# Where the output phase brings in the ScalarE square-root table: the head of the output phase and the per-row sum of squares

A Trainium2 kernel in Tile, reviewed for correctness before it was run.

## The reference

~~~python
import jax, jax.numpy as jnp
from jax import lax
import numpy as np
D_MODEL = 1024
BATCH = 1
SEQ = 1024
DEPTH = 1
N_META = 16
CHUNK = 128
META_PAD = CHUNK - N_META
RET_HEADS = 4
RET_DK = 128
RET_DV = 256
ATT_HEADS = 8
ATT_GROUPS = 2
ATT_HD = 128
WINDOW = 128
ROPE_THETA = 10000.0
EPS = 1e-6
NEG_INF = -1e30
RET_QK = RET_HEADS * RET_DK
RET_V = RET_HEADS * RET_DV
ATT_Q = ATT_HEADS * ATT_HD
ATT_KV = ATT_GROUPS * ATT_HD
IN_SPLIT = (RET_QK, RET_QK, RET_V, RET_V, ATT_Q, ATT_KV, ATT_KV, ATT_Q, D_MODEL, D_MODEL)
D_IN = 2 * RET_QK + 2 * RET_V + 2 * ATT_Q + 2 * ATT_KV + 2 * D_MODEL
kernel_name = "hybrid_retention_swa_encoder_block"
def _rms_norm(x, w):
    xf = x.astype(jnp.float32)
    y = xf * lax.rsqrt(jnp.mean(xf * xf, axis=-1, keepdims=True) + EPS)
    return (y * w.astype(jnp.float32)).astype(x.dtype)
def _split_in(z):
    parts = []
    start = 0
    for size in IN_SPLIT:
        parts.append(z[..., start:start + size])
        start += size
    return parts
def _rotary(t, pos):
    d = t.shape[-1]
    half = d // 2
    inv = ROPE_THETA ** (-jnp.arange(half, dtype=jnp.float32) * 2.0 / d)
    ang = pos[:, None] * inv[None, :]
    cos = jnp.cos(ang)[None, :, None, :]
    sin = jnp.sin(ang)[None, :, None, :]
    tf = t.astype(jnp.float32)
    t1, t2 = tf[..., :half], tf[..., half:]
    return jnp.concatenate([t1 * cos - t2 * sin, t2 * cos + t1 * sin], axis=-1)
def _pad_front(t):
    return jnp.pad(t, ((0, 0), (META_PAD, 0)) + ((0, 0),) * (t.ndim - 2))
def _retention_direction(q, k, v, log_gamma, strict):
    B, L, H, DK = q.shape
    DV = v.shape[-1]
    nc = L // CHUNK
    q = q.reshape(B, nc, CHUNK, H, DK)
    k = k.reshape(B, nc, CHUNK, H, DK)
    v = v.reshape(B, nc, CHUNK, H, DV)
    idx = jnp.arange(CHUNK, dtype=jnp.float32)
    rel = idx[:, None] - idx[None, :]
    vis = (rel > 0) if strict else (rel >= 0)
    decay = jnp.where(vis[None], jnp.exp(jnp.where(vis, rel, 0.0)[None] * log_gamma[:, None, None]), 0.0)
    s = jnp.einsum("bnihd,bnjhd->bnhij", q, k) * decay[None, None]
    inner = jnp.einsum("bnhij,bnjhv->bnihv", s, v)
    k_decay = jnp.exp((CHUNK - 1 - idx)[:, None] * log_gamma[None, :])
    kv = jnp.einsum("bnjhd,bnjhv->bnhdv", k * k_decay[None, None, :, :, None], v)
    chunk_decay = jnp.exp(CHUNK * log_gamma)[None, :, None, None]
    def step(state, kv_c):
        return chunk_decay * state + kv_c, state
    _, s_prev = lax.scan(step, jnp.zeros((B, H, DK, DV), jnp.float32), jnp.moveaxis(kv, 1, 0))
    s_prev = jnp.moveaxis(s_prev, 0, 1)
    q_decay = jnp.exp((idx + 1.0)[:, None] * log_gamma[None, :])
    cross = jnp.einsum("bnihd,bnhdv->bnihv", q * q_decay[None, None, :, :, None], s_prev)
    return (inner + cross).reshape(B, L, H, DV)
def _bidirectional_retention(q, k, v, log_gamma_f, log_gamma_b):
    fwd = _retention_direction(q, k, v, log_gamma_f, False)
    flip = lambda t: jnp.flip(t, axis=1)
    bwd = flip(_retention_direction(flip(q), flip(k), flip(v), log_gamma_b, True))
    return fwd + bwd
def _windowed_sink_attention(q, k, v, sink):
    B, Lp, H, hd = q.shape
    G = k.shape[2]
    R = H // G
    nb = Lp // CHUNK
    qb = q.reshape(B, nb, CHUNK, G, R, hd)
    def band(t):
        tp = jnp.pad(t, ((0, 0), (CHUNK, CHUNK), (0, 0), (0, 0))).reshape(B, nb + 2, CHUNK, G, hd)
        return jnp.concatenate([tp[:, :-2], tp[:, 1:-1], tp[:, 2:]], axis=2)
    kb, vb = band(k), band(v)
    km, vm = k[:, META_PAD:CHUNK], v[:, META_PAD:CHUNK]
    qpos = jnp.arange(Lp).reshape(nb, CHUNK)
    kpos = (jnp.arange(nb)[:, None] - 1) * CHUNK + jnp.arange(3 * CHUNK)[None, :]
    kp = kpos[:, None, :]
    ok = (jnp.abs(qpos[:, :, None] - kp) <= WINDOW) & (kp >= CHUNK) & (kp < Lp)
    scale = ATT_HD ** -0.5
    s_band = jnp.einsum("bnqgrd,bnkgd->bngrqk", qb, kb) * scale
    s_band = jnp.where(ok[None, :, None, None], s_band, NEG_INF)
    s_meta = jnp.einsum("bnqgrd,bmgd->bngrqm", qb, km) * scale
    s = jnp.concatenate([s_band, s_meta], axis=-1)
    sink_l = sink.astype(jnp.float32).reshape(G, R)[None, None, :, :, None, None]
    m = jnp.maximum(jnp.max(s, axis=-1, keepdims=True), sink_l)
    p = jnp.exp(s - m)
    p = p / (jnp.sum(p, axis=-1, keepdims=True) + jnp.exp(sink_l - m))
    o = (jnp.einsum("bngrqk,bnkgd->bnqgrd", p[..., :3 * CHUNK], vb)
         + jnp.einsum("bngrqm,bmgd->bnqgrd", p[..., 3 * CHUNK:], vm))
    return o.reshape(B, Lp, H, hd)
def _hybrid_layer(h, pre_w, w_in, dec_f, dec_b, ret_nw, w_rb, sink, w_ab, w_o, post_w):
    B, T, _ = h.shape
    u = _rms_norm(h, pre_w)
    z = u @ w_in
    rq, rk, rv, rg, aq, ak, av, ag, gr, ga = _split_in(z)
    pos = jnp.arange(T, dtype=jnp.float32)
    rq = _pad_front(_rotary(rq.reshape(B, T, RET_HEADS, RET_DK), pos))
    rk = _pad_front(_rotary(rk.reshape(B, T, RET_HEADS, RET_DK), pos) * (RET_DK ** -0.5))
    rv = _pad_front(rv.reshape(B, T, RET_HEADS, RET_DV).astype(jnp.float32))
    lg_f = jax.nn.log_sigmoid(dec_f.astype(jnp.float32))
    lg_b = jax.nn.log_sigmoid(dec_b.astype(jnp.float32))
    o_r = _bidirectional_retention(rq, rk, rv, lg_f, lg_b)[:, META_PAD:]
    mu = jnp.mean(o_r, axis=-1, keepdims=True)
    var = jnp.mean(jnp.square(o_r - mu), axis=-1, keepdims=True)
    o_r = ((o_r - mu) * lax.rsqrt(var + EPS)).reshape(B, T, RET_V)
    o_r = o_r * ret_nw.astype(jnp.float32) * jax.nn.silu(rg.astype(jnp.float32))
    y_r = o_r.astype(h.dtype) @ w_rb
    aq = _pad_front(_rotary(aq.reshape(B, T, ATT_HEADS, ATT_HD), pos))
    ak = _pad_front(_rotary(ak.reshape(B, T, ATT_GROUPS, ATT_HD), pos))
    av = _pad_front(av.reshape(B, T, ATT_GROUPS, ATT_HD).astype(jnp.float32))
    o_a = _windowed_sink_attention(aq, ak, av, sink)[:, META_PAD:].reshape(B, T, ATT_Q)
    o_a = o_a * jax.nn.silu(ag.astype(jnp.float32))
    y_a = o_a.astype(h.dtype) @ w_ab
    mix = jax.nn.sigmoid(gr) * y_r + jax.nn.sigmoid(ga) * y_a
    out = mix @ w_o
    return h + _rms_norm(out, post_w)
def setup_inputs(seed: int = 0) -> dict:
    key = jax.random.key(seed)
    ks = jax.random.split(key, 12)
    f32 = jnp.float32
    nrm = jax.random.normal
    base_decay = jnp.log(2.0 ** (5.0 + jnp.arange(RET_HEADS, dtype=f32)) - 1.0)
    return {
        "x": nrm(ks[0], (BATCH, SEQ, D_MODEL), f32),
        "meta_tokens": nrm(ks[1], (N_META, D_MODEL), f32),
        "pre_norm_w": 1.0 + 0.02 * nrm(ks[2], (DEPTH, D_MODEL), f32),
        "w_in": nrm(ks[3], (DEPTH, D_MODEL, D_IN), f32) * D_MODEL ** -0.5,
        "ret_decay_fwd": base_decay[None] + 0.1 * nrm(ks[4], (DEPTH, RET_HEADS), f32),
        "ret_decay_bwd": base_decay[None] + 0.1 * nrm(ks[5], (DEPTH, RET_HEADS), f32),
        "ret_norm_w": 1.0 + 0.02 * nrm(ks[6], (DEPTH, RET_V), f32),
        "w_ret_branch": nrm(ks[7], (DEPTH, RET_V, D_MODEL), f32) * RET_V ** -0.5,
        "attn_sink": 0.5 * nrm(ks[8], (DEPTH, ATT_HEADS), f32),
        "w_attn_branch": nrm(ks[9], (DEPTH, ATT_Q, D_MODEL), f32) * ATT_Q ** -0.5,
        "w_out": nrm(ks[10], (DEPTH, D_MODEL, D_MODEL), f32) * D_MODEL ** -0.5,
        "post_norm_w": 1.0 + 0.02 * nrm(ks[11], (DEPTH, D_MODEL), f32),
    }
def reference(x, meta_tokens, pre_norm_w, w_in, ret_decay_fwd, ret_decay_bwd, ret_norm_w,
              w_ret_branch, attn_sink, w_attn_branch, w_out, post_norm_w):
    B = x.shape[0]
    meta = jnp.broadcast_to(meta_tokens.astype(x.dtype)[None], (B, N_META, x.shape[-1]))
    h = jnp.concatenate([meta, x], axis=1)
    for layer in range(DEPTH):
        h = _hybrid_layer(h, pre_norm_w[layer], w_in[layer], ret_decay_fwd[layer], ret_decay_bwd[layer],
                          ret_norm_w[layer], w_ret_branch[layer], attn_sink[layer], w_attn_branch[layer],
                          w_out[layer], post_norm_w[layer])
    return h[:, N_META:]
_drawn_inputs = setup_inputs
def setup_inputs(seed=0):
    import zlib
    import numpy as np
    out = dict(_drawn_inputs(seed))
    spreads = {}
    factors = {}
    for name, (base, spread) in spreads.items():
        noise = np.random.default_rng([zlib.crc32(name.encode()), seed]).standard_normal(out[name].shape)
        drawn = base * np.exp(spread * noise) if base else spread * noise
        out[name] = __import__('jax').numpy.asarray(drawn.astype(out[name].dtype))
    for name, factor in factors.items():
        out[name] = (out[name] * factor).astype(out[name].dtype)
    return out
~~~

## The kernel before

This version passed the check below.

Parts that the change does not touch are left out, as marked.

~~~python
from contextlib import ExitStack
import concourse.bass as bass
import concourse.tile as tile
from concourse import mybir
from concourse._compat import with_exitstack
F32 = mybir.dt.float32
R = mybir.dt.float32r
AF = mybir.ActivationFunctionType
ALU = mybir.AluOpType
D = 1024
SEQ = 1024
NM = 16
T = NM + SEQ
P = 128
KT = D // P
NB = SEQ // P
NH = 4
EPS = 1e-6
SCALE = 128 ** -0.5
PIECES = [(0, 272), (272, 528), (528, 784), (784, 1040)]
HALVES = [(16, 528), (528, 1040)]
MW = 416
LEFT = 48
FILL = (5, 4, 5, 9, 8, 4, 5, 4, 5, 4, 5, 4, 5, 4, 5, 4, 5, 8, 5, 5, 8, 4, 5, 4, 5, 4, 5, 4, 5, 4, 6)
AHEAD = 36
BETWEEN = 3, 4
PRE = {u: (2, 3) if u > 5 else (2,) for u in range(2, 14)}
U_QK, U_V, U_G = 0, 4, 8
U_AK, U_AV, U_AQ, U_AG = 12, 13, 14, 18
U_GR, U_GA = 22, 26
# ... lines 31 to 33 left out
def block_kernel(ctx: ExitStack, tc: tile.TileContext, x0, xT, x, meta, w_in, w_rb, w_ab, w_out, post_w,
                 rope, tab, out):
    nc = tc.nc
    PSUM = bass.MemoryType.PSUM
    keep = ctx.enter_context(tc.tile_pool(name="keep", bufs=1))
    edge = ctx.enter_context(tc.tile_pool(name="edge", bufs=1, side="right"))
    w_stack = ExitStack()
    wp = w_stack.enter_context(tc.tile_pool(name="wp", bufs=1, side="right"))
    ps = ctx.enter_context(tc.tile_pool(name="ps", bufs=1, reuse_waits="tile", space=PSUM))
    dram = ctx.enter_context(tc.tile_pool(name="dram", bufs=1, space=bass.MemoryType.DRAM))
    banks = {"pj": 3, "p1": 2, "p2": 2, "p3": 1}
    def bank(tag, name):
        return ps.tile([P, 512], F32, tag=tag, bufs=banks[tag], name=name)
    pj, p1, p2, p3 = ((lambda name, tag=tag: bank(tag, name)) for tag in banks)
    oTr_d = dram.tile([KT, P, SEQ], F32, tag="oTr", name="oTr_d")
    oTa_d = dram.tile([KT, P, SEQ], F32, tag="oTa", name="oTa_d")
    rows_d = dram.tile([T], F32, tag="rows", name="rows_d")
    mx_d = dram.tile([KT, P, SEQ], F32, tag="mx", name="mx_d")
    tg_d = dram.tile([2 * KT, P, SEQ], F32, tag="tg", name="tg_d")
    e_d = {(u, p): dram.tile([P, 512], F32, tag=f"e{u}{p}", name=f"e{u}_{p}") for u in PRE for p in PRE[u]}
    xs_d = [dram.tile([4, P, 2, 512], F32, tag=f"xs{i}", name=f"xs{i}") for i in range(2)]
    pre_d = {n: [dram.tile([P, 4, 512], F32, tag=f"pre{n}{s}", name=f"pre{n}{s}") for s in range(2)]
# ... lines 56 to 72 left out
    vec = keep.tile([P, 2 * KT], F32, name="vec")
    nsink = edge.tile([P, 24], F32, name="nsink")[:, 0:4]
    dtab = keep.tile([P, 28], F32, name="dtab")
    rcol = keep.tile([P, 9], F32, name="rcol")
    rbc = keep.tile([P, T], F32, name="rbc")
    rnw = keep.tile([P, KT], F32, name="rnw")
    mhalf = keep.tile([P, 40], F32, name="mhalf")
    nc.vector.memset(mhalf, -0.5)
    def fetch_w(src, u):
        raw = [keep.tile([P, 4, 256], F32, tag="wr", bufs=2, name=f"wr{u}_{s}") for s in range(2)]
# ... lines 83 to 86 left out
    def w_views(u, name, second=True):
        t = wp.tile([P, 2176], R, tag="wb" if second else "wa", bufs=2, name=name)
# ... lines 89 to 98 left out
    def halves_w(u):
        hi, lo = [], []
        def split(t, act):
            h, l = w_views(u, f"w{u}_{len(hi)}", bool(hi))
            t = w_raw(t, h)
            if act:
# ... lines 105 to 116 left out
    big = [keep.tile([P, KT, LEFT + T], R, name=f"big{s}") for s in range(2)]
# ... lines 118 to 127 left out
    xm = wp.tile([P, KT, 32 + NM], R, tag="xm", bufs=1, name="xm")
# ... lines 129 to 135 left out
    def projT(w, c, name, mt=None, behind=None):
# ... lines 137 to 148 left out
        for k in range(KT):
            with follow(*behind()) if behind and k == KT // 2 else ExitStack():
                mm3(t[0:b - a, 0:256], xh[k][:, a:b], xl[k][:, a:b], wh(k, 0, 256), wl(k, 0, 256), k == 0, k == KT - 1)
        return t
    ra_stack = ExitStack()
    ra = ra_stack.enter_context(tc.tile_pool(name="ra", bufs=1, reuse_waits="tile"))
    ident = ra.tile([P, P], F32, name="ident")
    cr = ra.tile([P, T], F32, name="cr")
    sr = ra.tile([P, T], F32, name="sr")
    held = []
    BEHIND = ()
    def rope_late(t, a, b, o, nm):
        n = b - a
        m = ra.tile([P, 512], F32, tag="m", bufs=4, name=f"m_{nm}")
# ... lines 163 to 172 left out
    def rope_evac(t, a, b, o, nm):
        n = b - a
        m1, m2 = (ra.tile([P, 512], F32, tag="m", bufs=4, name=f"m{i}_{nm}") for i in (1, 2))
        nc.vector.tensor_tensor(m1[:, 0:n], t[:, 0:n], cr[:, a:b], ALU.mult)
        nc.vector.tensor_tensor(m2[64:128, 0:n], t[0:64, 0:n], sr[0:64, a:b], ALU.mult)
        rot = nc.vector.tensor_tensor(m2[0:64, 0:n], t[64:128, 0:n], sr[64:128, a:b], ALU.mult).ins
        nc.gpsimd.tensor_tensor(o[:, 0:n], m1[:, 0:n], m2[:, 0:n], ALU.add)
        return rot
    ra.tile([P, 48], F32, name="space_d")
    DT = ra.tile([P, NH, P], F32, tag="dt", bufs=1, name="DT")
    tabt = ra.tile([P, MW], F32, tag="tb", bufs=1, name="tabt")
    warm = ra.tile([P, 1], F32, name="warm")
    lg = ra.tile([P, 8], F32, name="lg")
    sumsq, ms, r2 = (ra.tile([P, 9], F32, name=n) for n in ("sumsq", "ms", "r2"))
    qd = ra.tile([P, 2 * NH, NB], F32, name="qd")
    kdr = ra.tile([P, 2 * NH, 9], F32, name="kdr")
    ra.tile([P, 8], F32, name="space_ra")
    nc.vector.memset(warm, 0.0)
    def exponentials(dect):
        v = nc.vector
# ... lines 193 to 218 left out
    def decay_table(hs):
        for h in hs:
            t = ra.tile([P, 3 * P], F32, tag="rw", bufs=1, name=f"dd{h}")[:, 0:P]
# ... lines 222 to 225 left out
    def kp_tile(name, dt=F32):
        return ra.tile([P, 4 * 272 + NM], dt, tag="kp", bufs=2, name=name)
    def kr_tile(name):
        return kp_tile(name)[:, 0:4 * 272].rearrange("p (i e) -> p i e", i=4)
    def evac_qk0(*pieces):
# ... lines 231 to 233 left out
        for i in pieces:
# ... lines 235 to 237 left out
            else:
                o = ra.tile([P, 512], F32, tag="q", bufs=6, name=f"qr0_{i}")
# ... lines 240 to 242 left out
    with tc.tile_pool(name="setup", bufs=1, reuse_waits="tile") as st:
        neg, na, e, e2, s_, ss, acc = (st.tile([P, 8], F32, name=n) for n in (
            "neg", "na", "e", "e2", "s_", "ss", "acc"))
        ecst, ex = (st.tile([P, 32], F32, name=n)[:, 0:28] for n in ("ecst", "ex"))
        head = st.tile([P, 40 + T], F32, name="head")
        dect, idx = head[:, 16:24], head[:, 24:29]
        xr = [head[:, 40:]] + [st.tile([P, T], F32, tag="xr", bufs=KT - 1, name=f"xr{k}") for k in range(1, KT)]
        wt = [], []
        raws = []
        for i in range(2):
            raws.append(keep.tile([P, 4, 256], F32, tag="wr", bufs=2, name=f"wr0_{i}"))
# ... lines 254 to 266 left out
        nc.scalar.dma_start(head[:, 0:568], x0[:, 0:568])
        nc.scalar.activation(warm, warm, AF.Exp)
        w0_part(0, 1)()
        nc.sync.dma_start(head[:, 568:], x0[:, 568:])
# ... lines 271 to 296 left out
        for k in range(KT):
# ... lines 298 to 300 left out
            for a, b in parts:
                high = nc.scalar.activation(xh[k][:, a:b], t[:, a:b], AF.Copy, scale=nw).ins
                with tc.issue_after(done) if done is not None and k > 2 else ExitStack():
                    low = nc.vector.scalar_tensor_tensor(xl[k][:, a:b], t[:, a:b], nw,
                                                         xh[k][:, a:b].bitcast(F32), op0=ALU.mult,
# ... lines 306 to 327 left out
        for c in range(9):
            a, b = cols(c)
            t = st.tile([P, D if c < 6 else T], F32, tag="xn" if c < 6 else "xr", bufs=6 if c < 6 else KT - 1,
# ... lines 331 to 339 left out
        vmeta0 = ra.tile([P, 272], F32, tag="ak", bufs=2, name="vmeta0")[0:NM, 0:256]
        first = [projT(wv0, 0, "pv0_0", vmeta0), projT(wv0, 1, "pv0_1"), projT(wv0, 2, "pv0_2")]
    ra.tile([P, 16], F32, name="space_q")
# ... lines 343 to 356 left out
    def load_mask():
        mask.append(ra.tile([P, MW], F32, tag="tb", bufs=1, name="mask"))
# ... lines 359 to 377 left out
    va = va_stack.enter_context(tc.tile_pool(name="va", bufs=1, reuse_waits="tile"))
    vah = va.tile([P, NB, 256], R, name="vah")
    vm = va.tile([P, 256], R, name="vm")
    vmt = va.tile([NM, 256], F32, name="vmt")
# ... lines 382 to 385 left out
    rp = r_stack.enter_context(tc.tile_pool(name="rp", bufs=1, reuse_waits="tile"))
    rp.tile([P, 48], F32, name="space_v")
    def space(name, n):
        if name not in spaces:
            spaces.append(name)
            rp.tile([P, n], F32, name=name)
    spaces = []
    def gen_qk(h):
# ... lines 394 to 400 left out
        for i, (a, b) in enumerate(HALVES):
            t = yield from proj(w, 0, a, b, f"pq{h}_{i}")
            o = ra.tile([P, 512], F32, tag="q", bufs=6, name=f"qr{h}_{i}")
# ... lines 404 to 407 left out
    def retention(h, fill, begin=lambda: None):
# ... lines 409 to 413 left out
        vmeta = ra.tile([P, 272], F32, tag="ak", bufs=2, name=f"vmeta{h}")[0:NM, 0:256] if h else None
# ... lines 415 to 425 left out
        def stage1(c):
            n = NM if c == 0 else P
            pv = first.pop(0) if first else projT(wv, c, f"pv{h}_{c}", vmeta)
            if c:
                vh = rp.tile([P, 256], R, tag="vh", bufs=4, name=f"vh{h}_{c}")
                vl = rp.tile([P, 256], R, tag="vl", bufs=4, name=f"vl{h}_{c}")
# ... lines 432 to 434 left out
            else:
# ... lines 436 to 438 left out
                dve_lo(vm[64:64 + n], pv, vm[0:n])
            tr = (p2 if h and c < 2 else p1)(f"tr{h}_{c}")
            nc.tensor.transpose(tr[0:n, 0:P], ksl(c), ident)
            if c > 0:
                nc.tensor.matmul(tr[:, P:2 * P], ksl(c), qs(q, c), start=True, stop=True)
            kd = {}
            for d in ("f", "b"):
                if d == "f" and c > 7 or d == "b" and c < 2:
                    continue
                sc = kd_(h, c, n) if d == "f" else kd_(NH + h, c, n)
# ... lines 449 to 457 left out
                a = rp.tile([P, P], R, tag="kh" + d, bufs=2, name=f"kh{d}{h}_{c}")
                b = rp.tile([P, P], R, tag="kl" + d, bufs=2, name=f"kl{d}{h}_{c}")
# ... lines 460 to 463 left out
            if c > 0:
                sd = rp.tile([P, P], F32, tag="sd", bufs=3, name=f"sd{h}_{c}")
                a = rp.tile([P, P], R, tag="sh", bufs=3, name=f"sh{h}_{c}")
                b = rp.tile([P, P], R, tag="sl", bufs=3, name=f"sl{h}_{c}")
# ... lines 468 to 472 left out
        def split_state(sr_, nm):
            space("space_S", 48)
            a = rp.tile([P, 256], R, tag="Sh", bufs=2, name=f"Sh{nm}")
            b = rp.tile([P, 256], R, tag="Sl", bufs=2, name=f"Sl{nm}")
# ... lines 477 to 479 left out
        def stage2(c):
# ... lines 481 to 491 left out
            if "f" in kd:
# ... lines 493 to 496 left out
                new = rp.tile([P, 256], F32, tag="S", bufs=2, name=f"Sf{h}_{c}")
# ... lines 498 to 510 left out
        kvb = [None] + [rp.tile([P, 256], F32, tag="kvb", bufs=NB - 1, name=f"kvb{h}_{c}") for c in range(1, NB)]
        op = [rp.tile([P, 256], F32, tag="op", bufs=NB, name=f"op{h}_{c}") for c in range(NB)]
        for i in range(2):
            qh.append(rp.tile([P, 512], R, tag="qh", bufs=2, name=f"qh{h}_{i}"))
            ql.append(rp.tile([P, 512], R, tag="ql", bufs=2, name=f"ql{h}_{i}"))
            pool_hi(qh[i], q[i])
            dve_lo(ql[i], q[i], qh[i])
        for c in range(9):
            if 0 < c < 8:
                stage1(c + 1)
            if c == 1:
                while pend:
                    pend.pop(0)()
            if h == 0 and c == 4:
                pins.extend((state["v"], state["vl"], state["S"]))
            if h == NH - 1 and c == 1:
                pre_fetch(6)
            if h == NH - 1 and c == 2:
                with tc.issue_after(state["vl"]):
                    pre_sums(6)
            if h == NH - 1 and c in (4, 6):
                fill(KT)
            if h == NH - 1 and 1 < c < 6:
                with tc.issue_after(state["vl"]):
                    turn_factors(*PIECES[c - 2])
            if h < NH - 1 and c == 4:
                with tc.issue_after(state["vl"]):
                    decay_table((h + 1,))
                if h == NH - 2:
                    load_mask()
            if h == 1 and c == 2:
                row_factors()
            stage2(c)
        ost = [None]
        def finish(c):
# ... lines 546 to 550 left out
            if c % 2 == 0:
                ost[0] = rp.tile([P, 2, 256], F32, tag="ost", bufs=2, name=f"ost{h}_{c}")
# ... lines 553 to 559 left out
        for c in range(NB, 0, -1):
            o = op[c - 1]
            if c > 1:
                nxt = kvb[c - 1]
                if c < NB:
                    nxt = rp.tile([P, 256], F32, tag="S", bufs=2, name=f"Sb{h}_{c}")
# ... lines 566 to 573 left out
            bs = rp.tile([P, 6], F32, tag="bs", bufs=2, name=f"bs{h}_{c}")
            mv = rp.tile([P, 2], F32, tag="mv", bufs=2, name=f"mv{h}_{c}")
            rs = rp.tile([P, 1], F32, tag="rs", bufs=2, name=f"rs{h}_{c}")
# ... lines 577 to 609 left out
    def split_q(hp, e_, i, js=(0, 1)):
        for j in js:
            at = hp // 2, 2 * i + j
            o = aq[hp][e_, i][:, 256 * j:256 * j + 256].rearrange("p (t q) -> p t q", q=32)
            if at not in aqs:
                aqs[at] = [aw.tile([P, 1024], R, tag=f"aq{t}", bufs=3, name=f"aq{t}{at[0]}_{at[1]}") for t in "hl"], set()
# ... lines 616 to 633 left out
    def gen_aq(hp, i, es=(0, 1)):
# ... lines 635 to 639 left out
        for e_ in es:
            t = yield from proj(wq[hp], P * e_, a, b, f"paq{hp}_{i}{e_}")
            o = ra.tile([P, 512], F32, tag="q", bufs=6, name=f"aq{hp}_{i}{e_}")
# ... lines 643 to 670 left out
    def gen_ak(g, pieces_=range(4)):
        if not wak:
            wak.append(load_w(w_in, U_AK))
        for i in pieces_:
            a, b = PIECES[i]
            t = yield from proj(wak[0], P * g, a, b, f"pak{g}_{i}")
            o = rotated_k[g, i] = ra.tile([P, 272], F32, tag="ak", bufs=2, name=f"akr{g}_{i}")
            (rope_evac if (g, i) == (1, 2) else rope_late)(t, a, b, o, f"ak{g}_{i}")
            if not g and i:
                keys(g, i - 1)
            yield
# ... lines 682 to 685 left out
    SUMS = ("T1", (0, 0), (0, 1), (0, 0)), ("T3", (0, 1), (1, 1), (0, 1)), ("T2", (1, 1), (1, 1), (0, 0)), (
        "T4", (1, 0), (1, 0), (1, 1))
    def sum_fetch(q):
        k, c = q // 2, slice(256 * (q % 2), 256 * (q % 2) + 256)
        for i in range(2):
            xsum[i] = t = ap.tile([P, 2, 256], F32, tag="xs", bufs=2, name=f"xs{i}{q}")
# ... lines 692 to 723 left out
    def pre_fetch(u, spare=False):
        n = P * len(PRE[u])
        if spare:
            t = wp.tile([P, 2176], R, tag="wa", bufs=2, name=f"we{u}").bitcast(F32)
            raw = [t[:, 1024 * j:1024 * j + 1024].rearrange("p (k e) -> p k e", k=4) for j in range(2)]
        else:
            raw = [keep.tile([P, 4, 256], F32, tag="wr", bufs=2, name=f"we{u}_{j}") for j in range(len(PRE[u]))]
# ... lines 731 to 733 left out
    def pre_sums(u, only=range(3)):
        raw, n = fetched_w[u], P * len(PRE[u])
        t = raw[-1]
        if n > P:
# ... lines 738 to 744 left out
    def pre_parts(u):
        t, n = fetched_w.pop(u)[-1], P * len(PRE[u])
        h, l = (v[:, 0, :, 0:n] for v in w_views(U_AQ, f"we{u}"))
        nc.scalar.copy(h, t[:, :, 0:n])
        dve_lo(l, t[:, :, 0:n], h)
        parts[u] = h, l
    def gen_pre(u):
# ... lines 752 to 757 left out
        for p in PRE[u]:
# ... lines 759 to 765 left out
            o = ra.tile([P, 512], F32, tag="m", bufs=4, name=f"e{u}_{p}")
# ... lines 767 to 808 left out
    val = [ra.tile([P, 512], R, tag="q", bufs=6, name=f"val{b}") for b in range(NB // 2)]
# ... lines 810 to 843 left out
    B = {n: [big[s][:, 4 * i:4 * i + 4, LEFT + half[j].start:LEFT + half[j].stop] for s in range(2)]
         for n, i, j in (("B11", 0, 0), ("T1", 0, 1), ("B21", 1, 0), ("B22", 1, 1))}
    PROD = {1: ("A11", "B11"), 2: ("A12", "B21"), 3: ("S4", "B22"), 4: ("A22", "T4"), 5: ("S1", "T1"),
# ... lines 847 to 849 left out
    def right(n, s, k):
        if n == "T4" and k == 3:
            return margins[s], lambda t: t.rearrange("p (a c) -> p a c", a=KT)
        return B[n][s][:, k], lambda t: t
    POST = {2: (0, 0), 7: (1, 1), 3: (0, 1), 4: (1, 0)}
    final = "o", 3, 4
    sub, mul, add = ALU.subtract, ALU.mult, ALU.add
    def stage(name, j=0, dt=F32):
        return (yp if j else lp).tile([P, 512], dt, tag=f"sg{int(j)}", bufs=8 if j else 7, name=name)
    def gtile(name):
        return gp.tile([P, 512], F32, tag="g", bufs=6, name=name)
# ... lines 861 to 864 left out
    class Phase:
# ... lines 866 to 876 left out
        def raw_tile(self, u, j):
            t = (lp if u % 2 else keep).tile([P, 4, 256], F32, tag="wr", bufs=2, name=f"wr{self.nm}{u}_{j}")
            self.raw[u, j] = t
            return t
        def split(self, u, p, src):
            h, l = (lp.tile([P, 4, P], R, tag=t, bufs=LEAD, name=f"{t}{self.nm}{u}_{p}") for t in ("lh", "ll"))
# ... lines 883 to 885 left out
        def prepare(self, u, p):
            if self.cur is not None and u // 2 != self.cur:
                self.raw = {}
            self.cur = u // 2
# ... lines 890 to 893 left out
            for q in (p, made):
                if self.fetch and q in POST and u not in self.early:
                    self.fetch(u, *POST[q])
            if made:
# ... lines 898 to 901 left out
            elif p == 7:
                t = lp.tile([P, 4, P], F32, tag="st", bufs=3, name=f"st{self.nm}{u}S3")
                g(t, self.block(u, "A11"), self.block(u, "A21"), sub)
                self.split(u, 7, t)
            elif p == 5:
                t = self.s[u] = lp.tile([P, 4, P], F32, tag="st", bufs=3, name=f"st{self.nm}{u}S")
# ... lines 908 to 917 left out
            elif u in self.early:
                t = lp.tile([P, 4, P], F32, tag="st", bufs=3, name=f"st{self.nm}{u}S4")
# ... lines 920 to 925 left out
        def product(self, u, p):
# ... lines 927 to 937 left out
            for k in range(4):
                (bh, as_), (bl, _) = (right(PROD[p][1], s, k) for s in range(2))
                mm3(as_(t), h[:, k], l[:, k], bh, bl, new and k == 0, k == 3, True)
            self.combine(u, p, st)
        def last_product(self, u, p):
# ... lines 943 to 958 left out
        def combine(self, u, p, st):
            def new(tag):
                return (lp if tag == "c1" else yp).tile([P, 512], F32, tag=tag, bufs=2, name=f"{tag}{self.nm}{u}")
# ... lines 962 to 970 left out
            if p == 1:
                copy("c1")
                e = self.e.pop((u, 2), None)
                if e is not None:
                    nc.vector.tensor_tensor(st["c1"], st["c1"], e, add)
                    self.post(u, 0, 0, st["c1"])
            elif p == 6 and (u, 3) in self.e:
                st["u2"] = new("u2")
                plus(st["u2"], self.e.pop((u, 3)), "X")
# ... lines 980 to 983 left out
            elif p == 6:
# ... lines 985 to 990 left out
                if early:
                    plus(st["u2"], st["u2"], "V")
                    done("V")
                    self.post(u, 0, 1, plus(st["u2"], st["u2"], "Y"))
            elif p == 7 and not apart:
                copy("u3")
                if (self.nm, u) == final[:2]:
                    done("X")
            elif p == 3 and (self.nm, u) == final[:2]:
                self.post(u, 0, 1, plus(st["u2"], st["u2"], "V"))
                done("V")
            elif p == 3 and not early:
                self.post(u, 0, 1, plus(new("c5") if apart else st["u2"], st["u2"], "Y"))
                done("Y")
            elif p == 4 and apart:
                self.post(u, 1, 0, plus(st["u2"], st["u2"], "W"))
                done("W")
            elif p == 4:
                self.post(u, 1, 0, st["X"][0], new("c5"))
                done("X")
            if "u3" in st and "Y" in st and "c22" not in st:
                st["c22"] = plus(new("c5") if (self.nm, u) == final[:2] else st["u3"], st["u3"], "Y")
                self.post(u, 1, 1, st["c22"])
                if early or 3 in self.pre.get(u, ()) or (self.nm, u) == final[:2]:
                    done("Y")
    LEAD = 6
    ORDER = (1, 5, 6, 2, 7, 3, 4)
# ... lines 1018 to 1035 left out
    def refill(nm, src):
# ... lines 1037 to 1047 left out
        def each(at, n, *fs):
            for k in range(4):
                at.setdefault(n + k if len(fs) > 1 else n + k // 2, []).extend([lambda f=f, k=k: f(k) for f in fs])
        def got(n):
            return lambda: get_pre(n)
# ... lines 1053 to 1087 left out
    def run(phases):
        jobs = [(ph, u, p) for ph, _ in phases for u, p in ph.seq]
        hooks, i = {}, 0
        for ph, src in phases:
            i += len(ph.seq)
            if src:
                for j, f in refill(ph.nm, src).items():
                    hooks.setdefault(i + j, []).extend(f)
        for u in (0, 1):
            hooks.setdefault(len(jobs) - len(ph_o.seq) - 11, []).insert(u, lambda u=u: ph_o.block(u, "A11"))
        for k, at in enumerate((16, 27, 46, 58)):
            hooks[at] = [lambda k=k: pre_load(k, act_src(w_out))]
            for i in range(4):
                hooks[at + 4 + 2 * i] = [lambda k=k, i=i: pre_split(k, i, near[0])]
        n = 0
        for i, (ph, u, p) in enumerate(jobs):
            while n < min(i + LEAD, len(jobs)):
                q, u_, p_ = jobs[n]
                q.prepare(u_, p_)
                n += 1
            yield
            ph.product(u, p)
            for f in hooks.get(i, ()):
                f()
    def w_loader(src, u0=None):
        def load(t, u, j):
            nc.sync.dma_start(t, src[u0[u] if u0 else u, :, 4 * j:4 * j + 4, :])
        return load
    def act_src(d):
        def src(o, k, j):
            nc.sync.dma_start(o, d[k, :, 512 * j:512 * j + 512])
        return src
    late, fetched = [], {}
    def z_fetch(u, i, j):
        if u < 8:
            d = (oTr_d if u < 4 else oTa_d)[2 * (u % 4) + i, :, 512 * j:512 * j + 512]
            v = gtile(f"v{u}{i}{j}")
            nc.sync.dma_start(v, d)
            fetched[u, i, j] = v, d
    def z_post(u, i, j, o, to=None):
        s = slice(512 * j, 512 * j + 512)
        to = o if to is None else to
        nc.vector.tensor_tensor(to, o, rbc[:, half[j]], mul)
        while late:
            late.pop()()
        if u >= 8:
            nc.scalar.activation(to, to, AF.Tanh, scale=0.5)
            nc.sync.dma_start(tg_d[2 * (u - 8) + i, :, s], to)
            return
        if u in (0, 1):
            z_fetch(u, i, j)
        v, d = fetched.pop((u, i, j))
        nc.scalar.activation(to, to, AF.Silu)
        def gated():
            nc.vector.tensor_tensor(to, to, v, mul)
            nc.sync.dma_start(d, to)
        late.append(gated)
    def kept(br, u, j):
        return br and j and u > 1
    def y_fetch(br):
        def fetch(u, i, j):
            s = slice(512 * j, 512 * j + 512)
            g = gtile(f"tg{br}_{u}{i}{j}")
            nc.sync.dma_start(g, tg_d[KT * br + 2 * u + i, :, s])
            m = None
            if kept(br, u, j):
                m = gtile(f"mr{u}{i}{j}")
                nc.sync.dma_start(m, mx_d[2 * u + i, :, s])
            fetched[br, u, i, j] = g, m
        return fetch
    def y_post(br):
        def post(u, i, j, o, to=None):
            s = slice(512 * j, 512 * j + 512)
            to = o if to is None else to
            g, m = fetched.pop((br, u, i, j))
            nc.vector.scalar_tensor_tensor(to, g, 1.0, o, op0=ALU.add, op1=ALU.mult)
            d = mx_d[2 * u + i, :, s]
            if m is not None:
                for b in range(2):
                    if (b, 1) not in ph_o.raw:
                        ph_o.raw_tile(b, 1)
                    v = slice(256 * b, 256 * b + 256)
                    nc.vector.tensor_tensor(ph_o.raw[b, 1][:, 2 * (u - 2) + i, :], to[:, v], m[:, v], ALU.add)
            elif br:
                nc.gpsimd.dma_start(d, to, accum_op=ALU.add)
            else:
                nc.sync.dma_start(d, to)
        return post
    pw = rbc[:, 0:D]
    rows, xres, scaled = {}, {}, []
    def o_head():
        nc.sync.dma_start(pw, post_w.partition_broadcast(P))
        nc.vector.tensor_scalar(pw, pw, 0.5, None, op0=mul)
        nc.scalar.activation(warm, warm, AF.Sqrt)
    def o_load(t, u, j):
        asked[:] = [nc.sync.dma_start(
            t, mx_d[4 * j:4 * j + 4, :, 256 * (u ^ 2):256 * (u ^ 2) + 256].rearrange("k p t -> p k t")).ins]
    def o_post(u, i, j, o, to=None):
        if not rows:
            o_head()
        r = 2 * (u ^ 2) + i
        s = slice(512 * j, 512 * j + 512)
        if r not in rows:
            rows[r] = (gp.tile([P, 3], F32, tag="ms2", bufs=4, name=f"ms2_{r}"), [], [])
            if u == 3:
                xres[i] = (lp if i else keep).tile([P, 4, 256], F32, tag="wr", bufs=2, name=f"xres{i}")
                xres[i] = xres[i].rearrange("p a b -> p (a b)")
                nc.sync.dma_start(xres[i], x[P * r:P * r + P])
        m2, parts, _ = rows[r]
        square(r, m2, j, o)
        to = o if to is None else to
        if u == 3:
            if not i:
                nc.vector.tensor_tensor(to, o, pw[:, s], mul)
            o = xres[i]
        parts.append((s, to, o))
        if len(parts) == 2:
            o_out(r)
    def square(r, m2, c, o):
        m1 = rows[r][2]
        jk = gtile(f"jk{r}_{c}")
        nc.scalar.activation(jk[:, 0:o.shape[1]], o, AF.Square, scale=0.5 / D ** 0.5, accum_out=m2[:, c:c + 1])
        if not m1:
            m1.append(gp.tile([P, 1], F32, tag="ms1", bufs=4, name=f"ms1_{r}"))
            nc.vector.tensor_scalar(m1[0], m2[:, c:c + 1], EPS, None, op0=ALU.add)
        elif r == 2 or (r, c) == (3, 2):
            nc.scalar.activation(m1[0], m2[:, c:c + 1], AF.Sqrt, bias=m1[0])
            nc.vector.reciprocal(m1[0], m1[0])
        else:
            nc.vector.tensor_tensor(m1[0], m2[:, c:c + 1], m1[0], ALU.add)
    def o_out(r):
        m2, parts, (m1,) = rows[r]
        if r not in (2, 3):
            nc.gpsimd.tensor_tensor(m1, m1, mhalf[:, 0:1], ALU.pow)
        for s, to, o in parts:
            if r in (2, 3):
                nc.vector.scalar_tensor_tensor(to, to, m1, o[:, s], op0=ALU.mult, op1=ALU.add)
                nc.sync.dma_start(out[P * r:P * r + P, s], to)
                continue
            nc.vector.scalar_tensor_tensor(to, o, m1, pw[:, s], op0=ALU.mult, op1=ALU.mult)
            nc.gpsimd.dma_start(out[P * r:P * r + P, s], to, accum_op=ALU.add)
    def o_tail(o, a):
        m2, parts, _ = rows[3]
        s = slice(a, a + 256)
        square(3, m2, 2 * (a // 256), o[:, s])
        if not a:
            scaled.append(gtile("scaled"))
        nc.vector.tensor_tensor(scaled[0][:, s], o[:, s], pw[:, s], mul)
        if a:
            parts.insert(0, (slice(0, 512), scaled[0], xres[1]))
            o_out(3)
        else:
            for c, t, _ in parts:
                nc.gpsimd.tensor_tensor(t, t, pw[:, c], mul)
    seq = [(u, p) for p in (1, 7, 5, 6, 2, 3, 4) for u in (0, 1)]
    seq += [(2, 1), (2, 5), (3, 1), (2, 6), (3, 5), (2, 2), (2, 7), (3, 6), (2, 4), (2, 3), (3, 2), (3, 3), (3, 7),
            (3, 4)]
    ph_o = Phase("o", seq, o_load, o_post, apart=(0, 1))
    steps = run([(Phase("z", sequence(16, (1, 3, 2, 5, 6, 7, 4)), w_loader(w_in, gates), z_post, z_fetch,
                        early=(0, 1), pre=PRE),
                  act_src(oTr_d)),
                 (Phase("r", sequence(4), w_loader(w_rb), y_post(0), y_fetch(0)), act_src(oTa_d)),
                 (Phase("a", sequence(4), w_loader(w_ab), y_post(1), y_fetch(1)), act_src(w_out)),
                 (ph_o, None)])
    a_stack = ExitStack()
    aw = w_stack.enter_context(tc.tile_pool(name="aw", bufs=1, reuse_waits="tile", side="right"))
    ap = a_stack.enter_context(tc.tile_pool(name="ap", bufs=1, reuse_waits="tile"))
    ap.tile([P, 48], F32, name="space_p")
    raw = [wp.tile([P, 384], F32, tag="xm", bufs=1, name="raw0"), ra.tile([P, 3 * P], F32, tag="rw", bufs=1, name="raw1")]
    mix = ra.tile([P, 4, P], R, tag="dt", bufs=1, name="mix")
    weights = [None] * 4
    MAIN, LAST, MARK = (1, 386, 32, 432), (305, 690, 336, 736), (338, 691, 0, 368)
    HALF = ((273, 354), (626, 707)), ((0, 96), (368, 464))
    def lay_weights():
        for i in range(4):
            n, zero = ((707, ((305, 338), (354, 386))), (737, ((16, 31), (336, 368), (384, 432))))[i % 2]
            weights[i] = ap.tile([P, n], F32, name=f"p{i}")
            for a, b in zero:
                nc.vector.memset(weights[i][:, a:b], 0.0)
        ap.tile([P, 32], F32, name="space_t")
    def mixed(k):
        g, n, y = chunks[k]
        c = slice(P * g, P * g + P)
        to_, low = mix.bitcast(F32), vmt
        if not n:
            r = 0 if y else 65
            for s, t in enumerate((vm[0:NM].bitcast(F32), low)):
                nc.sync.dma_start(to_[r:r + NM, 2 * y + s], t[:, c])
        b = n - 1 if y else n + 1
        if 0 <= b < NB:
            to, of = (slice(32, 96), slice(64, 128)) if y else (slice(0, 64), slice(0, 64))
            for s, t in enumerate((vah[:, b], low_value(b))):
                nc.sync.dma_start(to_[to, 2 * y + s], t[of, c].bitcast(F32))
    chunks = [(g, n, y) for g in range(2) for n in range(NB) for y in range(2)]
    def attention():
        oa = [None]
        st1, st2 = {}, {}
        def window(n, x_):
            left = P - 32 * x_
            if n == 0:
                wid = 176 + 32 * x_
                return 0, wid, mask[0][:, 304 - wid:304], NM, 0, LAST[x_] - wid
            wid = left + P + NM if n == NB - 1 else 304
            start = NM + 272 * ((n - 1) // 2) + P * ((n - 1) % 2) + P - left
            own, m = (left, left + P) if n % 2 else (left + NM, left)
            return start, wid, mask[0][:, 0:wid], own, m, MAIN[x_]
        def stage1(g, n, y):
            kh, kl = kT[g]
            ends = g and (n, y) >= (NB - 1, 0)
            nm_ = aw.tile([P, 2], F32, tag="nm", bufs=3, name=f"nm{g}_{n}{y}")
            den = aw.tile([P, 2], F32, tag="den", bufs=3, name=f"den{g}_{n}{y}")
            pp = weights[2 * (n % 2) + y]
            for hp in (2 * g, 2 * g + 1):
                for e_ in range(2):
                    if (g, n // 2) not in aqs or (hp, e_) not in aqs[g, n // 2][1]:
# ... lines 1303 to 1338 left out
            full = [(n, own)]
            if not y and n:
                full.insert(0, (n - 1, (1, 354)))
            if y and n < NB - 1:
                full.append((n + 1, (240, 608)))
            rows = 16 if (n, y) in ((0, 1), (NB - 1, 0)) else 96 if y else 81
            half = [MARK[2 * y + side] if rows == 16 else HALF[y][side][0] for side in range(2)]
            st1[g, n, y] = (full, rows, half)
        def stage2(g, n, y):
            full, rows, half = st1.pop((g, n, y))
            pp = weights[2 * (n % 2) + y]
            t1 = p1(f"pt1_{g}_{n}{y}")
# ... lines 1351 to 1354 left out
            for side, c in enumerate(half):
                latest[:] = [nc.tensor.transpose(t2[0:rows, P * side:P * side + P], pp[:, c:c + rows], ident).ins]
            w = 256 * len(full)
            ah, al = (ap.tile([P, 512], R, tag=f"pa{t}", bufs=1, name=f"pa{t}{g}_{n}{y}")[:, 0:w] for t in "hl")
            bh_, bl_ = (ap.tile([P, 256], R, tag=f"pb{t}", bufs=1, name=f"pb{t}{g}_{n}{y}")[0:rows] for t in "hl")
            nc.scalar.copy(ah, t1[:, 0:w])
            last["hi"] = nc.scalar.copy(bh_, t2[0:rows, 0:256]).ins
            dve_lo(al, t1[:, 0:w], ah)
            last["lo"] = dve_lo(bl_, t2[0:rows, 0:256], bh_)
            st2[g, n, y] = ([(b, ah[:, 256 * j:256 * j + 256], al[:, 256 * j:256 * j + 256])
                             for j, (b, _) in enumerate(full)], rows, bh_, bl_)
        def stage3(g, n, y):
            full, rows, bh_, bl_ = st2.pop((g, n, y))
            c = slice(P * g, P * g + P)
            po = p3(f"po{g}_{n}{y}")
            for j, (b, h_, l_) in enumerate(full):
                mm3(po[:, 0:256], vah[:, b, c], low_value(b)[:, c], h_, l_, j == 0, False)
            a = 0 if rows == 81 else 2
            mm3(po[:, 0:256], mix[0:rows, a], mix[0:rows, a + 1], bh_, bl_, False, True)
            if not y:
                oa[0] = ap.tile([P, 4, P], F32, tag="oa", bufs=2, name=f"oa{g}_{n}")
# ... lines 1376 to 1399 left out
        for k, chunk in enumerate(chunks):
            ends = k >= len(chunks) - 2
            with follow(*latest, *marks("exp", "sum")) if not ends else ExitStack():
                stage2(*chunk)
            if k == len(chunks) - 1:
                yield
            if k + 2 < len(chunks):
                with follow(*latest, *marks("oa")):
                    stage1(*chunks[k + 2])
                if k + 2 == 15:
                    keys(1, 0)
            if k < len(FILL):
                with follow(*latest):
                    fill(FILL[k])
            if k == len(chunks) - 2:
                yield
            with follow(*latest) if not ends else ExitStack():
                stage3(*chunk)
            if k + 2 < len(chunks):
                mixed(k + 2)
            if k in (12, 14, 21):
                x_to_out({12: 0, 14: 4, 21: 6}[k])
    BEGUN = {1: [(sum_fetch, 0)], 4: [(pre_fetch, 7)], 10: [(sum_row, 0, 0)], 11: [(sum_row, 0, 1)],
# ... lines 1423 to 1454 left out
    lp = ctx.enter_context(tc.tile_pool(name="lp", bufs=1, reuse_waits="tile", side="right"))
# ... lines 1456 to 1468 left out
    yp, gp, yt = (ctx.enter_context(tc.tile_pool(name=n, bufs=1, reuse_waits="tile")) for n in ("yp", "gp", "yt"))
    for n in ("T2", "T3", "T4"):
        B[n] = [yt.tile([P, 3 if n == "T4" else 4, 512], R, name=f"{n}{s}")[:, :, :] for s in range(2)]
# ... lines 1472 to 1492 left out
def arrange(inputs):
# ... lines 1494 to 1508 left out
    small = [i["pre_norm_w"][0].reshape(KT, P).T, i["ret_norm_w"][0].reshape(KT, P).T, np.tile(dec, (P, 1)), idx,
# ... lines 1510 to 1524 left out
_OUT = ((SEQ, D), "float32")
def kernel(**inputs):
# ... lines 1527 to 1531 left out
    for name, a in arrange(inputs).items():
        arrays[f"in_{name}_dram"] = a
        args.append(nc.dram_tensor(f"in_{name}_dram", a.shape, mybir.dt.from_np(a.dtype), kind="ExternalInput").ap())
    args.append(nc.dram_tensor("out_0_dram", _OUT[0], mybir.dt.from_np(np.dtype(_OUT[1])), kind="ExternalOutput").ap())
# ... lines 1536 to 1540 left out
~~~

## The change

The output phase needs Sqrt on ScalarE only for its last rows, so the table is brought in ahead of time by a throwaway activation. The earlier version ran that activation on the scratch tile `warm` in `o_head`, where no data of the output phase tied it to a place. The new version runs it once, directly after the first Square of the phase. It reads that row's fresh sum of squares and writes into the junk tile `jk`, so a data dependence holds the table load behind the first real work of the phase.

~~~diff
--- before.py
+++ after.py
@@ -1177,9 +1177,8 @@
     rows, xres, scaled = {}, {}, []
     def o_head():
         nc.sync.dma_start(pw, post_w.partition_broadcast(P))
         nc.vector.tensor_scalar(pw, pw, 0.5, None, op0=mul)
-        nc.scalar.activation(warm, warm, AF.Sqrt)
     def o_load(t, u, j):
         asked[:] = [nc.sync.dma_start(
             t, mx_d[4 * j:4 * j + 4, :, 256 * (u ^ 2):256 * (u ^ 2) + 256].rearrange("k p t -> p k t")).ins]
     def o_post(u, i, j, o, to=None):
@@ -1206,8 +1205,10 @@
     def square(r, m2, c, o):
         m1 = rows[r][2]
         jk = gtile(f"jk{r}_{c}")
         nc.scalar.activation(jk[:, 0:o.shape[1]], o, AF.Square, scale=0.5 / D ** 0.5, accum_out=m2[:, c:c + 1])
+        if len(rows) == 1 and not m1:
+            nc.scalar.activation(jk[:, 0:1], m2[:, c:c + 1], AF.Sqrt)
         if not m1:
             m1.append(gp.tile([P, 1], F32, tag="ms1", bufs=4, name=f"ms1_{r}"))
             nc.vector.tensor_scalar(m1[0], m2[:, c:c + 1], EPS, None, op0=ALU.add)
         elif r == 2 or (r, c) == (3, 2):
~~~

## The check

The check is the build for the chip, then a run in the instruction-level simulator with its race detector on. The run must end, and the outputs must be finite and agree with the reference within bounds. The ways it can end:

A. it passes
B. a data race: two accesses to the same memory (SBUF, PSUM or DRAM) that nothing orders, a PSUM bank conflict among them
C. a semaphore race: a wait that different increments can meet, or an increment or clear that is not ordered with a wait and can change what the wait sees
D. deadlock or hang: instructions wait on each other for ever, whether the build finds the cycle, the simulator stops, or the run times out
E. NaN or inf turns up in an output or on the way
F. wrong values: finite, but they differ from the reference by more than the check allows
G. a read of memory that was never written or still holds another tile's data, or an access out of bounds
H. the build refuses the kernel: no space, an operand or instruction that the hardware rules do not allow, or a check of the builder such as low-precision accumulation
I. the chip stops the program with an error

## The review, before the run

**How often the new line runs.** `o_post` adds `rows[r]` before it calls `square`, so the first call sees `len(rows) == 1` and an empty `m1`. The same call then does `m1.append(...)`. A second call for that row fails `not m1`, and a first call for any other row sees `len(rows) >= 2`. `o_tail` calls `square(3, ...)` once row 3 has already been squared for one part in `o_post`, by which time other rows exist. The new Sqrt is therefore issued exactly once, for the first row that `o_post` receives.

**Input.** `m2[:, c:c + 1]` is written by `accum_out=m2[:, c:c + 1]` of the Square just before it, on the same engine. The Trainium skill (VectorE: DVE Perf Modes) warns that a same-engine read of a fresh ScalarE accumulator is stale without a semaphore. Here both accesses are on tile operands, so the framework tracks the read after write. The passing version already had this pattern: for `r == 2`, `activation(m1[0], m2[:, c:c + 1], AF.Sqrt, bias=m1[0])` follows the Square that fills the same column. Only the column just written is read, so nothing uninitialised is touched.

**Output.** `jk[:, 0:1]` overlaps the Square's `jk[:, 0:o.shape[1]]`. This is a write after write on ScalarE to one tile, which is tracked. Nothing ever reads `jk`, so its first column may hold anything finite. Both operands are 128 partitions by 1, fp32 and in SBUF.

**Other readers of `m2`.** `nc.vector.tensor_scalar(m1[0], m2[:, c:c + 1], EPS, ...)` reads the same column on VectorE. Two SBUF reads do not conflict. The next Square of the row writes a different column. Reuse of the `ms2` slot (4 buffers, 8 rows) must now also wait for the Sqrt, which finishes early.

**Slots.** `jk` takes one of the 6 `g` slots at its first write, which is still the Square. The order of first writes under `g` is unchanged. The slot is held for one more ScalarE instruction, and that instruction waits only on the Square ahead of it. No new edge runs from a later tile to an earlier one, so no slot cycle can form. No tile is added, so SBUF use does not grow.

**The removed line.** `activation(warm, warm, AF.Sqrt)` wrote only `warm`, and no shown code takes a value from it. `o_head` still loads `pw` and scales it by 0.5 before any use. Dropping the access can only shorten the life of `warm`. If left-out code rebinds `warm` to a tile that is now never written, the kernel already has such tiles in `space_d` and `space_ra`.

**PSUM.** The added instruction touches no bank. Reading `o` remains the Square's job, so bank release is unchanged.

**Numerics.** `m2` is a sum of squares, so Sqrt gets a nonnegative finite input. The results that count (`m1`, `to`, `parts`) are computed as before. The real square roots for row 2 and for `(3, 2)` keep their operands and their bias. If another table had to be loaded in between, the cost would be time, not values.

**Table sets.** In the shown output phase ScalarE's explicit functions are Square and Sqrt. Tanh and Silu appear only in `z_post`. Placing the load after the first Square of the phase suits that.

**Least trusted place.** One instruction more on ScalarE and one fewer in `o_head` may make the scheduler interleave the hand-ordered tail (`follow`, `issue_after`, `asked`) differently. Those are ordering edges from earlier instructions, and the new instruction adds none backwards, so this should move only time.

A 95%, B 1%, C 0.5%, D 1%, E 0.5%, F 0.5%, G 0.5%, H 0.8%, I 0.2%.

Forecast: A

## The result

The version passed the check.

## An earlier try

An earlier version of this change deadlocked:

~~~text
DeadlockException: Deadlock detected!
Tile wrz4_0_8160 (needed by I-8161, InstDMACopy from kernel.py::1114) is waiting for a slot of tag 'wr' of pool 'keep' (bufs=2); all of that tag's slots are held by wrz2_0_7842, wrz2_1_7902.
Tile lhz2_1_7844 (needed by I-7846, InstTensorCopy from kernel.py::883) is waiting for a slot of tag 'lh' of pool 'lp' (bufs=6); all of that tag's slots are held by lhz0_4_7795, lhz0_6_7645, lhz0_7_7736, lhz1_4_7812, lhz1_6_7696, lhz1_7_7778.
Tile wrz5_0_8189 (needed by I-8190, InstDMACopy from kernel.py::1114) is waiting for a slot of tag 'wr' of pool 'lp' (bufs=2); all of that tag's slots are held by wrz3_0_7874, wrz3_1_7932.
Tile stz3S3_8038 (needed by I-8039, InstTensorTensor from kernel.py::904) is waiting for a slot of tag 'st' of pool 'lp' (bufs=3); all of that tag's slots are held by stz2S3_8010, stz2S_7901, stz3S_7931.
If the tiles on a line above must be live at the same time, raise bufs= for their tag or give some of them another tag.
  line 1537, in kernel: with tile.TileContext(nc, schedule_with_timeline_sim=True) as tc:
~~~

From that version to this one:

~~~diff
--- before.py
+++ after.py
@@ -1201,19 +1201,19 @@
             o = xres[i]
         parts.append((s, to, o))
         if len(parts) == 2:
             o_out(r)
     def square(r, m2, c, o):
         m1 = rows[r][2]
         jk = gtile(f"jk{r}_{c}")
         nc.scalar.activation(jk[:, 0:o.shape[1]], o, AF.Square, scale=0.5 / D ** 0.5, accum_out=m2[:, c:c + 1])
         if len(rows) == 1 and not m1:
-            nc.scalar.activation(warm, m2[:, c:c + 1], AF.Sqrt)
+            nc.scalar.activation(jk[:, 0:1], m2[:, c:c + 1], AF.Sqrt)
         if not m1:
             m1.append(gp.tile([P, 1], F32, tag="ms1", bufs=4, name=f"ms1_{r}"))
             nc.vector.tensor_scalar(m1[0], m2[:, c:c + 1], EPS, None, op0=ALU.add)
         elif r == 2 or (r, c) == (3, 2):
             nc.scalar.activation(m1[0], m2[:, c:c + 1], AF.Sqrt, bias=m1[0])
             nc.vector.reciprocal(m1[0], m1[0])
         else:
             nc.vector.tensor_tensor(m1[0], m2[:, c:c + 1], m1[0], ALU.add)
     def o_out(r):
~~~

## Which parts matter

Each of these was run through the same check:

- the change without its part at lines 1181 to 1181 (from `nc.scalar.activation(warm, warm, AF.Sqrt)`) of the kernel before: passed the check
- the change without its part at lines 1210 to 1210 (from `if not m1:`) of the kernel before: passed the check

## Why

The new Sqrt needs an input that comes late and a destination that may live late. Its input is `m2[:, c:c + 1]`, which `accum_out` of the Square just above writes. Its destination is `jk[:, 0:1]`, a tile of tag `g` in pool `gp` that the same Square has just filled. Both are tile operands, so the read after write on `m2` and the write after write on `jk` are tracked. The shown code never reads `jk` back, so no result depends on the value.

The line runs once. `o_post` enters `rows[r]` before it calls `square`. The first call then finds `len(rows) == 1` and an empty `m1`, and the append follows in the same call.

The riskiest choice is the destination, and the earlier try decides it. That try differed only in writing `warm` in place of `jk[:, 0:1]`, and it deadlocked. `warm` comes from `ra`, a pool on its own `ra_stack`. Pools `yp`, `gp` and `yt` are opened later, on the same default side. An output-phase write to `warm` that needs `m2` keeps that piece of `ra` in use until the output phase has produced a row. The z phase must run long before that, and it needs tiles of the later pools. If one of those tiles lies on the bytes of `warm`, the circle closes.

The deadlock listing fits. In code order the six `lh` holders, `lhz0_6`, `lhz1_6`, `lhz0_7`, `lhz1_7`, `lhz0_4` and `lhz1_4`, come before the waiter `lhz2_1`, which waits for one of them to be released. Likewise `wrz2_0` and `wrz2_1` precede `wrz4_0`, `wrz3_0` and `wrz3_1` precede `wrz5_0`, and the three `st` holders precede `stz3S3`. All four are later tiles waiting on earlier ones, the normal direction, so none of them alone is the cycle.

The stall is at products 6, 7 and 4 of units 0 and 1. `PROD` shows that product 4 reads `T4`, a tile of `yt`; the entries for 6 and 7 are left out. The edge that closes the circle is not in the listing.

A late mention of `warm` is not a fault in itself. `nc.scalar.activation(warm, warm, AF.Sqrt)` stood in `o_head` in the kernel before, which passed. The run that kept that line beside the new one passed too. Its input is `warm`, so it needs nothing from the output phase and can be issued while `ra` is still in use. Of the versions shown, only the one with the late input together with the early tile broke the build.

The run without the new Sqrt, with the old line removed, passed as well. Neither part is needed for correctness, because the rows that use Sqrt issue their own with `bias=m1[0]`.

The evidence does not settle which later tile, if any, shares the bytes of `warm`, nor where `ra_stack` is closed, since those lines are left out. It also does not show whether the new place saves time: no timing is printed.

## On a chip

The pass does not show that the throwaway Sqrt saves a table load on a chip; the Trainium skill (ScalarE: Activation LUTs) puts a switch to a different set at about 2.7 µs and has the compiler back end place the loads, and no chip run is shown. A stale read of the accumulator would also be harmless here, because the shown code never reads `jk`.

## The review in hindsight

The forecast was right. The deciding step was the slot argument: the extra instruction "waits only on the Square ahead of it" and "No new edge runs from a later tile to an earlier one, so no slot cycle can form." That holds because the destination is `jk`, which the Square has already placed.

There is one omission, which did not touch the verdict on this version. The review named the scheduler's interleaving of the tail as the least trusted place, and said of the removed line, among other things, that dropping it "can only shorten the life of `warm`." That is correct, but it passed by the hazard next to it. The same Sqrt written into `warm` is the version that deadlocked. Asking which pool each operand belongs to would have pointed to it: `warm` is in `ra` on `ra_stack`, while `m2` and `jk` are in `gp`, opened later.

## What to carry to other kernels

When a dummy instruction is moved to follow late data, check the pool of its destination as well as its input. A scratch tile of an early pool that is written from a late value can stay in use past the point where later work needs its space. A place to consider for the throwaway result is a tile that is already live at that point and whose overwritten part nothing reads afterwards; check what waits for that tile's slot as well. When a deadlock listing shows only later tiles waiting for earlier ones, look for an edge outside it, such as a late access to an early pool's tile.
